# A change to a kernel

A Trainium2 kernel in Tile. Each change is traced through the code before it is run; then its result is given, and at the end why.

## The inputs

From the reference program:

~~~python
D_MODEL = 1024
BATCH = 1
SEQ = 512
DEPTH = 2
HEAD_DIM = 64
GMLP_WIDTH = D_MODEL // 4
GMLP_GROUPS = GMLP_WIDTH // HEAD_DIM
GMLP_CHUNK = 128
DSA_WIDTH = 3 * D_MODEL // 8
DSA_HEADS = DSA_WIDTH // HEAD_DIM
DSA_PATTERNS = ((128, 1), (512, 4), (2048, 16))
DSA_BLOCK = 64
GDN_WIDTH = D_MODEL - GMLP_WIDTH - DSA_WIDTH
GDN_HEADS = GDN_WIDTH // HEAD_DIM
GDN_CONV = 5
GDN_CHUNK = 64
ROT_DIM = HEAD_DIM // 4
ROPE_THETA = 500000.0
N_EXPERTS = 16
D_EXPERT = D_MODEL
EC_CAPACITY = 2
PLE_DIM = 256
NORM_EPS = 1e-6
MASK_VALUE = -1e30
IN_SPLITS = (GMLP_WIDTH, GMLP_WIDTH, DSA_WIDTH, DSA_WIDTH, DSA_WIDTH,
             3 * GDN_WIDTH, GDN_WIDTH, 2 * GDN_HEADS, 2 * GDN_HEADS)
IN_WIDTH = sum(IN_SPLITS)
MIX_WIDTH = GMLP_WIDTH + DSA_WIDTH + GDN_WIDTH
kernel_name = 'hybrid_bidir_encoder_block'
F32 = jnp.float32
~~~

The reference program's inputs, by name, type and shape:

~~~text
x: float32 [1, 512, 1024]
p: float32 [2, 1, 512, 256]
positions: int32 [1, 512]
g_mix: float32 [2, 1024]
w_in: float32 [2, 1024, 3224]
ln_v_g: float32 [2, 4, 64]
ln_v_b: float32 [2, 4, 64]
w_s: float32 [2, 4, 128, 128]
b_s: float32 [2, 4, 128]
q_norm_g: float32 [2, 64]
k_norm_g: float32 [2, 64]
conv_w: float32 [2, 5, 1152]
a_log: float32 [2, 2, 6]
dt_bias: float32 [2, 2, 6]
o_norm_g: float32 [2, 64]
w_out: float32 [2, 1024, 1024]
g_ffn: float32 [2, 1024]
w_router: float32 [2, 1024, 16]
w_e_gate: float32 [2, 16, 1024, 1024]
w_e_up: float32 [2, 16, 1024, 1024]
w_e_down: float32 [2, 16, 1024, 1024]
w_ple: float32 [2, 256, 1024]
g_ple: float32 [2, 1024]
g_ple_gate: float32 [2, 1024]
w_ple_gate: float32 [2, 1024, 1024]
~~~

## The kernel

This version passes the check below. Parts that the changes do not touch are left out, as marked.

~~~python
import math
from collections import deque
from contextlib import ExitStack
from itertools import chain
import numpy as np
import concourse.bass as bass
import concourse.tile as tile
from concourse import mybir
F32 = mybir.dt.float32
F32R = mybir.dt.float32r
I32 = mybir.dt.int32
AF = mybir.ActivationFunctionType
ALU = mybir.AluOpType
AX = mybir.AxisListType
PSUM = bass.MemoryType.PSUM
DRAM = bass.MemoryType.DRAM
D = 1024
S = 512
DEPTH = 2
NT = S // 128
KD = D // 128
# ... lines 22 to 24 left out
NE = 16
CAP = 64
C = 32
NCH = S // C
EPS = 1e-6
THETA = 500000.0
# ... lines 31 to 39 stand in the diff
    r = np.arange(128)
    same = (r[:, None] // C) == (r[None, :] // C)
    loc = r % C
    b = np.arange(C)
    parts = {}
    parts["ident"] = np.eye(128)
    parts["iota"] = np.broadcast_to(np.arange(1, CAP + 1)[None, :], (128, CAP))
    parts["mgt"] = same & (r[:, None] > r[None, :])
    parts["mlt"] = same & (r[:, None] < r[None, :])
# ... lines 49 to 65 stand in the diff
        (np.float32(THETA) ** (-np.arange(8, dtype=np.float32) * np.float32(2.0) / np.float32(16)))[None, :], (128, 8))
    parts["upto"] = r[:, None] <= r[None, :]
    parts["ones"] = np.ones((128, 128))
    off, cols = {}, []
    o = 0
    for k, v in parts.items():
        v = np.asarray(v, np.float32).reshape(128, -1)
        off[k] = (o, v.shape[1])
        cols.append(v)
        o += v.shape[1]
    d = np.abs(r[:, None] - (np.arange(S + 384)[None, :] - 384))
    cnt = (d <= 64).astype(np.int64) + ((d % 4 == 0) & (d <= 256)) + (d % 16 == 0)
    am = np.where(cnt > 0, np.log(np.maximum(cnt, 1)), -1e30).astype(np.float32)
    return np.ascontiguousarray(np.concatenate(cols, 1)), off, am
# ... lines 80 to 90 stand in the diff
    def __init__(self, ctx, tc, A, out, dbg=None, layers=DEPTH, stop=None):
        self.ctx, self.tc, self.nc, self.A, self.out = ctx, tc, tc.nc, A, out
        self.dbg = dbg or {}
        self.layers = layers
        self.stop = stop
        self.halves = None
        self.cp = ctx.enter_context(tc.tile_pool(name="const", bufs=1))
        self.ps = ctx.enter_context(tc.tile_pool(name="ps", bufs=1, space=PSUM))
    def mark(self, label):
        pass
    def tap(self, name, ap):
        if name in self.dbg:
            self.nc.sync.dma_start(self.dbg[name], ap)
    def pb(self, shape, name, dtype=F32):
        return self.ps.tile(shape, dtype, tag="b", name=name, bufs=2)
    def pc(self, shape, name, dtype=F32):
        return self.ps.tile(shape, dtype, tag="c", name=name, bufs=2)
    def pg(self, shape, name, dtype=F32):
        return self.ps.tile(shape, dtype, tag="g", name=name, bufs=4)
    def slot(self, name):
        return self.cp.tile([128, 2048], F32, tag="slot", name=name, bufs=SLOTS)
    def gslot(self, name):
        return self.cp.tile([128, 2048], F32, tag="gslot", name=name, bufs=2)
# ... lines 114 to 121 left out
    def small(self, shape, name, bufs=1):
        return self.sm.tile(shape, F32, tag="s_" + name, name=name, bufs=bufs)
    def cst(self, name):
        o, n = COFF[name]
        return self.const[:, o:o + n] if o < CKEEP else self.mconst[:, o - CKEEP:o - CKEEP + n]
    def ppar(self, l, name):
        o, n = PP[name]
        return self.pp[:, l, o:o + n]
# ... lines 130 to 136 left out
        v.tensor_scalar(x, ss, scale, eps, op0=ALU.mult, op1=ALU.add)
# ... lines 138 to 140 left out
        for _ in range(3):
# ... lines 142 to 149 left out
        v.tensor_scalar(x, ss, scale, eps, op0=ALU.mult, op1=ALU.add)
# ... lines 151 to 153 left out
        for _ in range(3):
# ... lines 155 to 157 left out
        nc, cp, A = self.nc, self.cp, self.A
        self.const = cp.tile([128, CKEEP], F32, name="cst")
        self.ident = self.cst("ident")
# ... lines 161 to 168 left out
        nc, A = self.nc, self.A
# ... lines 170 to 184 left out
        pi = self.cp.tile([128, NT], I32, name="pos_i")
# ... lines 186 to 215 left out
    def split(self, hi, lo, src, scale=1.0):
        self.nc.scalar.activation(rr_(hi), src, AF.Copy, scale=scale)
# ... lines 218 to 222 left out
        ts = slice(t * 128, (t + 1) * 128)
        for half in range(2):
# ... lines 225 to 229 left out
    def wtile(self, src, cols, nk=KD):
        tv = self.slot("w")[:, :nk * cols].rearrange("p (k n) -> p k n", k=nk)
        self.nc.sync.dma_start(tv, src.rearrange("(k p) n -> p k n", p=128))
        return tv
    def wplan(self, specs):
        self.wq, self.wraw = list(specs), []
        self.wload()
    def wload(self, small=False):
        if self.wq:
            src, cols, nk = self.wq.pop(0)
            if small:
                kp = nk // 4
                raw = [self.t(1 + i % 2, [128, kp, cols], "wraw") for i in range(4)]
                for i in range(4):
                    self.nc.sync.dma_start(raw[i], src[i * kp * 128:(i + 1) * kp * 128, :]
                                           .rearrange("(k p) n -> p k n", p=128))
                self.wraw.append((raw, cols, nk))
            else:
                self.wraw.append(([self.wtile(src, cols, nk)], cols, nk))
    def wnext(self, ahead=True, small=False, gain=None, pieces=1, dve=0):
        raw, cols, nk = self.wraw.pop(0)
        n = nk * cols
        if n <= 1024:
            both = self.slot("whl")
            hi, lo = (both[:, i * 1024:i * 1024 + n] for i in range(2))
        else:
            hi, lo = self.slot("whi")[:, :n], self.slot("wlo")[:, :n]
        hi, lo = (a.rearrange("p (k n) -> p k n", k=nk) for a in (hi, lo))
        kp = nk // len(raw)
        for i, w in enumerate(raw):
            ks = slice(i * kp, (i + 1) * kp)
            step = max(kp // pieces, 1)
            for j, k in enumerate(range(0, kp, step)):
                ks = slice(i * kp + k, i * kp + k + step)
                wk = w[:, k:k + step]
                if gain is not None:
                    self.nc.gpsimd.tensor_tensor(wk, wk, gain[:, ks, None].to_broadcast([128, step, cols]), op=ALU.mult)
                self.nc.scalar.activation(rr_(hi[:, ks, :]), wk, AF.Copy)
                e = self.nc.vector if dve and j % dve == dve - 1 else self.nc.gpsimd
                e.tensor_tensor(rr_(lo[:, ks, :]), wk, hi[:, ks, :], op=ALU.subtract)
# ... lines 270 to 275 stand in the diff
        pe.matmul(p, lh, rl, start=False, stop=False)
        pe.matmul(p, ll, rh, start=False, stop=last)
    def proj_tok(self, w, t, name):
        cols = sum(hi.shape[2] for hi, _ in w)
        p = self.pb([128, cols], name)
# ... lines 281 to 286 left out
    def proj_cols(self, p, w, t, ks, k0=0):
        ts = slice(t * 128, (t + 1) * 128)
        for k in ks:
            self.mm3(p, rr_(self.xh[k // 4][:, k % 4, ts]), rr_(self.xl[k // 4][:, k % 4, ts]),
                     w[0][:, k - k0, :], w[1][:, k - k0, :], k == 0, k == KD - 1)
    def mixer(self, l):
        nc, tc, A = self.nc, self.tc, self.A
        with tc.tile_pool(name=f"mix{l}", bufs=1, reuse_waits="tile") as mp:
# ... lines 295 to 297 left out
            self.p2 = lambda shape, name: mp.tile(shape, F32, tag="p2", name=name, bufs=2)
# ... lines 299 to 321 left out
            tv = lambda name: self.slot(name).rearrange("p (k n) -> p k n", k=4)
# ... lines 323 to 334 left out
            wq = self.wnext(ahead=False)
            next(qkv, None)
            self.gdn_inv(l)
            self.gmlp_out(l)
            if l == 0:
                self.trig()
# ... lines 341 to 353 stand in the diff
        def piece(gen):
            nonlocal last
            with ExitStack() as st:
                if last is not None:
                    st.enter_context(self.tc.issue_after(last))
                r = next(gen, None)
# ... lines 360 to 366 left out
    def interleave(self, lead, fill):
        piece, owed = self.in_order(), 0.0
        for _ in range(INIT):
            piece(fill)
        while True:
            r = piece(lead)
            if r is None:
                return
            owed += r
            while owed > OWED:
                r = piece(fill)
                if r is None:
                    break
                owed -= r
# ... lines 381 to 383 left out
        v, act, pe, pool_e = nc.vector, nc.scalar, nc.tensor, nc.gpsimd
        at = [self.slot("att") for _ in range(3)]
# ... lines 386 to 396 left out
        gT = self.small([128, 2], "gT")
        pool_e.tensor_scalar(gT[:, 0:1], self.ppar(l, "qk_g")[:, 0:1], 0.125, None, op0=ALU.mult)
        pool_e.tensor_copy(gT[:, 1:2], self.ppar(l, "qk_g")[:, 1:2])
# ... lines 400 to 439 left out
        self.wload(small=True)
# ... lines 441 to 445 left out
        nc, A = self.nc, self.A
        v, act, pe, pool_e = nc.vector, nc.scalar, nc.tensor, nc.gpsimd
# ... lines 448 to 477 left out
    def gmlp_out(self, l):
# ... lines 479 to 484 left out
        for j in range(2):
# ... lines 486 to 494 left out
            for t in range(NT):
                pe.transpose(pt[:, t, :], ya[:, t, :], self.ident)
            self.split(self.yTa[0][:, j, :], self.yTa[1][:, j, :], pt.rearrange("p t c -> p (t c)"), 0.5)
    def attn_v(self, l, wv):
        self.mark("attn_v")
        for t in range(NT):
            p = self.pb([128, 384], "vp")
# ... lines 502 to 512 stand in the diff
        yb = [self.slot("yTb")[:, :3 * S].rearrange("p (j n) -> p j n", j=3) for _ in range(2)]
        self.yTb = yb
        PTs = {}
        def first(j, t):
            ps = [self.pb([128, S], "sc") for _ in range(2)]
            for half in range(2):
                cs = slice(half * S // 2, (half + 1) * S // 2)
# ... lines 520 to 523 left out
        def softmax(p, t):
# ... lines 525 to 530 left out
            act.activation(P, P, AF.Exp, bias=mx, accum_out=sm_)
            v.reciprocal(sm_, sm_)
            v.tensor_scalar(P, P, sm_, None, op0=ALU.mult)
            return P
        def second(j, t, hp, P):
# ... lines 536 to 542 stand in the diff
            po = self.pc([128, 128], "po")
            for kt in range(NT):
                for hp in range(2):
                    pe.matmul(po[64 * hp:64 * hp + 64, :], self.vat[j][:, kt, hp * 64:hp * 64 + 64],
                              PTs[j, t, hp][:, kt, :], start=(kt == 0), stop=(kt == NT - 1))
            ts = slice(t * 128, (t + 1) * 128)
            self.split(yb[0][:, j, ts], yb[1][:, j, ts], po)
        units = [(j, t) for j in range(3) for t in range(NT)]
        Ps = {}
        for i in range(len(units) + 2):
            self.mark("core")
# ... lines 554 to 568 stand in the diff
        v, act, pe, pool_e = nc.vector, nc.scalar, nc.tensor, nc.gpsimd
        og = self.small([128, 64], "og")
        self.row(og, l, "o_g")
        ad = self.small([128, 2, 12], "ad")
        o = PR["a_log"][0]
        nc.scalar.dma_start(ad, A["pr"][l:l + 1, o:o + 24].to_broadcast([128, 24]))
        gate = self.gate = self.one([128, NT, 384], "gate")
# ... lines 576 to 607 left out
        v.scalar_tensor_tensor(g, u, -1.0, bc12(ea), op0=ALU.mult, op1=ALU.mult)
        self.tap("g", g)
        self.tap("beta", beta)
        gs = self.small([128, 2, NT, 6], "gs")
# ... lines 612 to 651 stand in the diff
            wts = ahead or self.wnext()
            for b in blocks:
                self.mark("qkv")
                part, j = divmod(b, 3)
# ... lines 656 to 661 left out
                raw = self.t(1, [128, S + 4], "raw")
# ... lines 663 to 696 left out
                if b == 6:
                    self.qk_norms(pss, ktok)
                    ahead = self.wnext()
# ... lines 700 to 705 left out
    def qk_norms(self, pss, ktok):
        self.mark("qkv")
        v, pool_e = self.nc.vector, self.nc.gpsimd
        rk = self.rk = self.small([128, NT, 12], "rk")
        nk = self.nk = self.small([128, NT, 6], "nk")
        f = lambda a: a.rearrange("p t g -> p (t g)")
        ssx = self.rsqrt(f(rk), f(pss), 48, 1.0, 4 * EPS)
        v.tensor_tensor(nk, ssx.rearrange("p (t g) -> p t g", t=NT)[:, :, 0:6], rk[:, :, 0:6], op=ALU.mult)
        br = self.br = self.small([128, 2, 32], "br")
        v.memset(br[:, :, 24:32], 0.0)
        for dr in range(2):
# ... lines 717 to 728 stand in the diff
        KQT, g, rk = self.KQT, self.g, self.rk
        AT = self.AT = self.gslot("AT").rearrange("p (d m b) -> p d m b", d=2, m=32)
        pool_e.memset(AT[:, :, 24:32, :], 0.0)
# ... lines 732 to 737 stand in the diff
            for dr in range(2):
                pool_e.tensor_tensor(GC[:, dr], g[:, t, 6 * dr:6 * dr + 6, None].to_broadcast([128, 6, 32]),
                                cm[:, dr, None, :].to_broadcast([128, 6, 32]), op=ALU.mult)
            pD = self.pg([128, 2, 6, 32], "pD")
            for dr in range(2):
                pe.matmul(pD[:, dr], self.cst("mgt") if dr == 0 else self.cst("mlt"), GC[:, dr],
# ... lines 744 to 749 left out
            for hp in range(2):
                pG = self.pg([128, 3, 2, 32], "pG")
                lanes = slice(64 * hp, 64 * hp + 64)
                for j in range(3):
                    for c in range(4):
                        n = 4 * t + c
                        ko = 32 * (n % 2)
                        rhs = KQT[lanes, j, n, :].rearrange("p (two s) -> p two s", two=2)
                        if n % 2:
                            rhs = rhs[:, ::-1, :]
                        pe.matmul(pG[32 * c:32 * c + 32, j], KQT[lanes, j, n, ko:ko + 32], rhs, start=True, stop=True)
                for dr in range(2):
                    Eh = E[:, dr].rearrange("p (j two) b -> p j two b", two=2)[:, :, hp, :]
# ... lines 763 to 768 stand in the diff
        v, act, pe, pool_e = nc.vector, nc.scalar, nc.tensor, nc.gpsimd
        br, AT = self.br, self.AT
        brT = self.small([128, 2, 32], "brT")
        v.transpose(brT, br)
        v.tensor_scalar(brT, brT, -1.0, None, op0=ALU.mult)
        X = self.gslot("X").rearrange("p (c i j) -> p c i j", c=2, i=32)
        for dr in range(2):
# ... lines 776 to 786 left out
    def gdn_inv_T(self, l):
        self.mark("invT")
        v, pe, br, X = self.nc.vector, self.nc.tensor, self.br, self.X
        XT = self.XT = self.gslot("XT").rearrange("p (d m b) -> p d m b", d=2, m=32)
        for dr in range(2):
            Xd = X[:, dr] if dr == 0 else X[:, dr].rearrange("p i j -> p j i")
            v.transpose(XT[:, dr].rearrange("p m t -> p t m"), Xd)
        v.tensor_tensor(XT[:, :, 0:24], XT[:, :, 0:24], br[:, :, 0:24, None].to_broadcast([128, 2, 24, 32]), op=ALU.mult)
# ... lines 795 to 840 stand in the diff
                    pool_e.tensor_tensor(St1, St, DC[:, n, :, :, None].to_broadcast([128, 2, 3, 64]), op=ALU.mult)
# ... lines 842 to 873 stand in the diff
        v, act, pe = nc.vector, nc.scalar, nc.tensor
        o_sum = self.o_sum
        so = self.small([128, NT, 6], "so")
        ro_ = self.small([128, NT, 6], "ro_")
        self.yTc = [self.slot("yTc")[:, :3 * S].rearrange("p (j n) -> p j n", j=3) for _ in range(2)]
        rq = self.rk[:, :, 6:12]
        for t in range(NT):
            sq = self.t(1, [128, 6, 64], "sqo")
            act.activation(sq.rearrange("p h d -> p (h d)"), o_sum[:, t, :], AF.Square)
            v.tensor_reduce(so[:, t, :], sq, axis=AX.X, op=ALU.add)
        v.tensor_tensor(so, so, rq, op=ALU.mult)
        v.tensor_tensor(so, so, rq, op=ALU.mult)
        f = lambda a: a.rearrange("p t g -> p (t g)")
# ... lines 887 to 892 stand in the diff
            pt = self.pc([128, 3, 128], "ycp")
            for j in range(3):
                pe.transpose(pt[:, j, :], o_sum[:, t, j * 128:(j + 1) * 128], self.ident)
            ts = slice(t * 128, (t + 1) * 128)
            self.split(self.yTc[0][:, :, ts], self.yTc[1][:, :, ts], pt)
    def w_out_first(self, l):
        self.new_x()
        self.load_x(range(NT))
        for c0, cols in WO_COLS:
            wh, wl = self.wnext()
            for t in range(NT):
                self.mark("w_out1")
                p = self.pb([128, cols], "op")
                ts = slice(t * 128, (t + 1) * 128)
                for k in range(5):
# ... lines 908 to 910 left out
                    y, kk = (self.yTa, k) if k < 2 else (self.yTb, k - 2)
# ... lines 912 to 915 left out
    def w_out_last(self, l):
        self.mark("w_out2")
        w = self.wo2
        for t in range(NT):
            for half in range(2):
                p = self.pb([128, 512], "op")
                ts = slice(t * 128, (t + 1) * 128)
                for k in range(3):
                    self.mm3(p, rr_(self.yTc[0][:, k, ts]), rr_(self.yTc[1][:, k, ts]), w[half][0][:, k, :],
                             w[half][1][:, k, :], k == 0, k == 2)
                xv = self.x(t)[:, half * 512:half * 512 + 512]
                self.nc.vector.tensor_tensor(xv, p, xv, op=ALU.add)
            if "x_mix" in self.dbg:
                self.nc.sync.dma_start(self.dbg["x_mix"][:, t, :], self.x(t))
    def moe(self, l):
        nc, tc, A = self.nc, self.tc, self.A
# ... lines 932 to 947 stand in the diff
        rs = ep.tile([128, NT], F32, name="rs")
        mc = ep.tile([128, 256], F32, tag="OT", name="mc", bufs=3)
        nc.scalar.dma_start(mc, A["cst"][:, CROUTE:])
        mcr = ep.tile([128, 256], F32R, tag="OT", name="mcr", bufs=3)
        pool_e.tensor_copy(mcr, mc)
# ... lines 953 to 959 left out
        for t in range(NT):
            ts, c1 = slice(t * 128, (t + 1) * 128), slice(t, t + 1)
            act.activation(rr_(hl[:, t, :]), self.x(t), AF.Square, accum_out=ss[:, c1])
            self.rsqrt1(rs[:, c1], ss[:, c1], 1.0 / D, EPS)
            for half in range(2):
                p = self.pc([128, 4, 128], "nt")
                for k in range(4):
                    kk = half * 4 + k
# ... lines 968 to 986 left out
        wk = ep.tile([64, S // 2], F32, tag="OT", name="topk", bufs=3)
# ... lines 988 to 997 left out
        v.tensor_reduce(thr, rev, axis=AX.X, op=ALU.min)
# ... lines 999 to 1008 left out
        pe.matmul(pr, upto, rr_(ge), start=True, stop=False)
# ... lines 1010 to 1015 left out
        slots = ep.tile([128, 2, NT, NE], F32, tag="OT", name="slots", bufs=3)
# ... lines 1017 to 1048 left out
        self.xe, self.OT, self.gsl = {}, {}, {}
        def gather(qd):
            self.mark("gather")
            OH = ep.tile([128, NT, 4, CAP], F32, tag="OH", name="OH", bufs=1)
            for t in range(NT):
                v.tensor_tensor(rr_(OH[:, t]), iota[:, None, :].to_broadcast([128, 4, CAP]),
                                rank[:, t, 4 * qd:4 * qd + 4, None].to_broadcast([128, 4, CAP]), op=ALU.is_equal)
            OHf = rr_(OH.rearrange("p t e s -> p t (e s)"))
            xe = self.gslot("xe").rearrange("p (k n) -> p k n", k=KD)
            for pi in (0, 1):
                self.xe[2 * qd + pi] = xe[:, :, 128 * pi:128 * pi + 128]
            for kp in range(4):
# ... lines 1061 to 1071 stand in the diff
                v.tensor_copy(rr_(affr[:, :, :, 0]), aff)
                v.tensor_tensor(rr_(affr[:, :, :, 1]), aff, affr[:, :, :, 0], op=ALU.subtract)
                v.tensor_copy(rr_(rsr[:, :, 0]), rs)
                v.tensor_tensor(rr_(rsr[:, :, 1]), rs, rsr[:, :, 0], op=ALU.subtract)
            for pi in (2 * qd, 2 * qd + 1):
                s0 = 128 * (pi % 2)
# ... lines 1078 to 1080 left out
                OT = ep.tile([128, NT, 128], F32, tag="OT", name="OT", bufs=3)
# ... lines 1082 to 1090 left out
                gsl = ep.tile([128, 4], F32, tag="gsl", name="gsl", bufs=4)
                v.tensor_reduce(gsl[0:64, 0:1], pgs[0:64, 0:2], axis=AX.X, op=ALU.add)
                v.tensor_reduce(gsl[64:128, 0:1], pgs[64:128, 2:4], axis=AX.X, op=ALU.add)
                v.tensor_reduce(gsl[:, 3:4], pgs[:, 4:6], axis=AX.X, op=ALU.add)
# ... lines 1095 to 1101 stand in the diff
                ring.remove("slot")
# ... lines 1103 to 1122 stand in the diff
                self.mark("experts")
                wt = [etile(ws[ei][q * 256:(q + 1) * 256, :]) for ei in range(2)]
                for k in range(2):
                    kk = q * 2 + k
                    for nh in range(2):
                        for ei in range(2):
                            pe.matmul(pt[nh][64 * ei:64 * ei + 64, :], lhs[:, kk, 64 * ei:64 * ei + 64],
# ... lines 1130 to 1135 left out
        def scatter(pi, yh, yl):
            self.mark("scatter")
            OT = self.OT.pop(pi)
# ... lines 1139 to 1153 left out
        for pi in range(NE // 2):
# ... lines 1155 to 1171 left out
            sg = ep.tile([128, 1024], F32, tag="sg", name="sg", bufs=1)
# ... lines 1173 to 1176 left out
            pU = [self.pg([128, 512], "pUp") for _ in range(2)]
            run(gemm([A["w_e_up"][l, i] for i in es_], xe, pU))
            hid = ep.tile([128, 1024], F32, tag="hid", name="hid", bufs=1)
            hidT = ep.tile([128, KD, 128], F32, tag="hidT", name="hidT", bufs=2)
# ... lines 1181 to 1187 left out
            if pi == 5:
                for part in (hh, hl):
                    for t in range(NT):
                        pool_e.tensor_tensor(self.x(t), self.x(t), part[:, t, :], op=ALU.add)
            self.mark("experts")
            for nh in range(2):
# ... lines 1194 to 1200 stand in the diff
            pY = [self.pg([128, 512], "pY") for _ in range(2)]
            run(gemm([A["w_e_down"][l, i] for i in es_], hidT, pY))
            yh = ep.tile([128, 1024], F32, tag="yh", name="yh", bufs=1)
            yl = ep.tile([128, 1024], F32, tag="yl", name="yl", bufs=1)
            for nh in range(2):
                ns = slice(nh * 512, nh * 512 + 512)
# ... lines 1207 to 1219 left out
        OT = self.OT.pop(pi)
        yh = ep.tile([128, 1024], F32, tag="yh", name="yh", bufs=1)
        yl = ep.tile([128, 1024], F32, tag="yl", name="yl", bufs=1)
        for c in range(4):
            self.mark("experts")
            cs = slice(256 * c, 256 * c + 256)
            pY = self.pg([128, 256], "pY")
            for half in range(2):
                rows = slice(512 * half, 512 * half + 512)
# ... lines 1229 to 1235 stand in the diff
                        pe.matmul(pY[64 * ei:64 * ei + 64, :], hidT[:, 4 * half + k, 64 * ei:64 * ei + 64],
                                  wt[ei][:, k, :], start=(half + k == 0), stop=(half * k == 3))
            act.activation(rr_(yh[:, cs]), pY, AF.Copy, scale=gsl[:, 0:1])
            v.scalar_tensor_tensor(rr_(yl[:, cs]), pY, gsl[:, 0:1], yh[:, cs], op0=ALU.mult, op1=ALU.subtract)
            self.mark("scatter")
# ... lines 1241 to 1246 left out
                junk = ep.tile([128, 256], F32, tag="hid", name="junk", bufs=1)
# ... lines 1248 to 1260 left out
        v.tensor_reduce(ssum, sq2, axis=AX.X, op=ALU.add)
# ... lines 1262 to 1278 left out
                    th = ep.tile([128, 256], F32, tag="OT", name="th5", bufs=3)
# ... lines 1280 to 1302 left out
def layout(inp):
    f = {k: np.asarray(a) for k, a in inp.items()}
    L = DEPTH
    pp = np.concatenate([
        f["conv_w"].reshape(L, 5, 9, 128).transpose(3, 0, 2, 1).reshape(128, L, 45),
# ... lines 1308 to 1314 stand in the diff
    arrays = {
        "x": f["x"], "positions": f["positions"],
        "pT": f["p"][:, 0].transpose(0, 2, 1),
        "w_in": f["w_in"],
# ... lines 1319 to 1325 left out
def kernel(**inputs):
# ... lines 1327 to 1330 left out
    A = {k: nc.dram_tensor(f"in_{k}_dram", a.shape, mybir.dt.from_np(a.dtype), kind="ExternalInput").ap()
# ... lines 1332 to 1337 left out
~~~

## The check

Each version is built for the chip and then run in the instruction-level simulator with its race detector on. The run must end, and the outputs must be finite and agree with the reference within bounds. A version can fail by a data race, a semaphore race, a deadlock, NaN or inf, wrong values, a read of memory that it has not written, or a refusal by the build. The simulator fills memory that was never written with NaN and refuses most reads of bytes that still belong to an earlier tile. Tile gives a tile its slot at its first write; tiles of one tag take their slots in the order in which the code first writes them, while other ready work may be reordered; a deadlock over slots is found when the kernel is built.

## Change 1, to the kernel above

~~~diff
--- before.py
+++ after.py
@@ -31,9 +31,10 @@
 C_AU, C_BQ, C_CQ, C_GATE, C_A = 0, 512, 1664, 2816, 3200
 SLOTS = 12
 P1 = 4
+WX = 5
 OWED = 0.5
 INIT = 3
-FILLS = (1.9, 1.5, 1.1)
+FILLS = (0.5, 1.6, 0.6, 1.5)
 QKV_BLOCKS = ((4, 5), (2, 3), (0, 1), (6, 7), (8,))
 WO_COLS = ((0, 384), (384, 384), (768, 256))
 def shape_constants():
@@ -49,17 +50,11 @@
     parts["cmask"] = np.stack([loc[:, None] <= b[None, :], loc[:, None] >= b[None, :]], 1)
     parts["negm"] = np.stack([np.where(b[None, :] >= loc[:, None], 0.0, -30000.0),
                               np.where(b[None, :] <= loc[:, None], 0.0, -30000.0)], 1)
-    lane = np.arange(64)
-    eg = np.zeros((128, 2, 2, 2, 64))
+    parts["mle"] = same & (r[:, None] <= r[None, :])
+    parts["mge"] = same & (r[:, None] >= r[None, :])
     ci = np.zeros((128, 4, 64))
-    for half in range(2):
-        for par in range(2):
-            inc = (r // C) == (2 * half + par)
-            eg[:, half, 0, par] = inc[:, None] & (loc[:, None] <= lane[None, :] % C)
-            eg[:, half, 1, par] = inc[:, None] & (loc[:, None] >= lane[None, :] % C)
     for c in range(4):
         ci[:, c] = ((r // C) == c)[:, None]
-    parts["egm"] = eg
     parts["cim"] = ci
     parts["bones"] = np.stack([r < 64, r >= 64], 1)
     parts["invf"] = np.broadcast_to(
@@ -80,11 +75,14 @@
 CONST, COFF, AMASK = shape_constants()
 CROUTE = CONST.shape[1] - 256
 CKEEP = 128 + CAP
-PP = {"conv": (0, 45), "b_s": (45, 4), "qk_g": (49, 2), "g_ffn": (51, 8), "g_pg": (59, 8)}
-PPW = 67
+PP = {"conv": (0, 45), "b_s": (45, 4), "qk_g": (49, 2), "g_ffn": (51, 8), "g_pg": (59, 8), "g_exp": (67, 8)}
+PPW = 75
 PR = {"ln_g": (0, 256), "ln_b": (256, 256), "q_g": (512, 64), "k_g": (576, 64), "o_g": (640, 64),
       "a_log": (704, 12), "dt": (716, 12), "g_ple": (728, 1024), "g_mix": (1752, 1024)}
 PRW = 2776
+def every(n, kk):
+    o = 128 * n * (kk // n) + kk % n
+    return slice(o, o + 127 * n + 1, n)
 def rr_(ap):
     return ap.bitcast(F32R)
 class K:
@@ -270,6 +268,27 @@
         if ahead:
             self.wload(small)
         return rr_(hi), rr_(lo)
+    def wv_rows(self):
+        nc, parts = self.nc, []
+        for i in range(2):
+            raw, cols, nk = self.wraw.pop(0)
+            for w in raw:
+                pair = []
+                for _ in range(2):
+                    r = len(parts) * 2 + len(pair)
+                    if r == 15:
+                        tv = self.one([128, 384], "wv15")
+                    else:
+                        if r % 5 == 0:
+                            buf = self.slot("wv")
+                        tv = buf[:, 384 * (r % 5):384 * (r % 5) + 384]
+                    pair.append(tv)
+                nc.scalar.activation(rr_(pair[0]), w[:, 0], AF.Copy)
+                nc.gpsimd.tensor_tensor(rr_(pair[1]), w[:, 0], pair[0], op=ALU.subtract)
+                parts.append([rr_(a) for a in pair])
+            if i == 0:
+                self.wload(small=True)
+        return parts
     def mm3(self, p, lh, ll, rh, rl, first, last):
         pe = self.nc.tensor
         pe.matmul(p, lh, rh, start=first, stop=False)
@@ -341,13 +360,13 @@
             nc.scalar.dma_start(self.amask, A["amask"])
             self.attn_qk(l, wq)
             self.gdn_inv_T(l)
-            wv = [self.wnext(small=True), self.wnext()]
+            self.U1 = self.slot("U1")[:, :NT * 384].rearrange("p (t n) -> p t n", t=NT)
+            wv = self.wv_rows()
             other = chain(self.attn_v(l, wv), self.core(l), self.w_out_first(l))
-            self.interleave(self.gdn_scan(l), other)
+            self.interleave(chain(self.gdn_scan(l), self.gdn_out(l)), other)
             for _ in other:
                 pass
             self.wo2 = [self.wnext() for _ in range(2)]
-            self.gdn_out(l)
         self.w_out_last(l)
     def in_order(self):
         last = None
@@ -502,11 +521,15 @@
             for i in range(2):
                 self.mark("attn_v")
                 for k in (4 * i, 4 * i + 2):
-                    self.proj_cols(p, wv[i], t, range(k, k + 2), 4 * i)
+                    ts = slice(t * 128, (t + 1) * 128)
+                    for kk in (k, k + 1):
+                        self.mm3(p, rr_(self.xh[kk // 4][:, kk % 4, ts]), rr_(self.xl[kk // 4][:, kk % 4, ts]),
+                                 wv[kk][0], wv[kk][1], kk == 0, kk == KD - 1)
                     yield 1.0
                 self.qk_rest()
             for j in range(3):
                 self.nc.scalar.activation(self.vat[j][:, t, :], p[:, 128 * j:128 * j + 128], AF.Copy)
+        self.wload()
     def core(self, l):
         nc, mp = self.nc, self.mp
         v, act, pe = nc.vector, nc.scalar, nc.tensor
@@ -536,7 +559,7 @@
             pt = self.pc([128, NT, 128], "ptp")
             for kt in range(NT):
                 pe.transpose(pt[:, kt, :], P[:, kt * 128:(kt + 1) * 128], self.ident)
-            PT = self.p2([128, NT, 128], "PT")
+            PT = self.t(1 + hp, [128, NT, 128], "PT")
             act.activation(PT, pt, AF.Copy)
             PTs[j, t, hp] = PT
         def third(j, t):
@@ -554,15 +577,15 @@
             if i < len(units):
                 Ps[i] = first(*units[i])
                 yield 1.1
-            if 0 <= i - 2:
-                self.mark("core")
-                third(*units[i - 2])
-                yield 0.9
             if 0 <= i - 1 < len(units):
                 for hp in range(2):
                     self.mark("core")
                     second(*units[i - 1], hp, Ps[i - 1][hp])
                     yield 0.5
+            if 0 <= i - 2:
+                self.mark("core")
+                third(*units[i - 2])
+                yield 0.9
     def gate_decay(self, l):
         self.mark("gate")
         nc, A, mp = self.nc, self.A, self.mp
@@ -612,40 +635,34 @@
         v.tensor_copy(gs[:, 0], g[:, :, 0:6])
         for t in range(NT):
             v.tensor_copy(gs[:, 1, NT - 1 - t, :], g[:, t, 6:12])
-        egm = self.cst("egm").rearrange("p (h d e l) -> p h d e l", h=2, d=2, e=2)
         cim = self.cst("cim").rearrange("p (c l) -> p c l", c=4)
-        pe_all = self.pg([128, 240], "pexp")
-        pEG = pe_all[:, 0:96].rearrange("p (t c h) -> p t c h", t=NT, c=4)
-        pDC = pe_all[:, 96:192].rearrange("p (t c d j) -> p t c d j", t=NT, c=4, d=2)
-        pDD = pe_all[:, 192:240].rearrange("p (d t h) -> p d t h", d=2, t=NT)
-        for half in range(2):
-            for par in range(2):
-                cc = 2 * half + par
-                lanes = slice(64 * half, 64 * half + 64)
-                pe.matmul(pEG[lanes, :, cc, :], egm[:, half, 0, par, :], gs[:, 0], start=True, stop=True)
-                pe.matmul(pEG[lanes, :, 3 - cc, :], egm[:, half, 1, par, :], gs[:, 1], start=True, stop=True)
+        pe_all = self.pg([128, 192], "pexp")
+        pDC = pe_all[:, 0:96].rearrange("p (t c d j) -> p t c d j", t=NT, c=4, d=2)
+        pDD = pe_all[:, 96:192].rearrange("p (i d t h) -> p i d t h", i=2, d=2, t=NT)
         for c in range(4):
             for par in range(2):
                 lanes = slice(64 * par, 64 * par + 64)
                 for dr in range(2):
                     pe.matmul(pDC[lanes, :, 3 - c if dr else c, dr, :], cim[:, c, :], gs[:, dr, :, par::2],
                               start=True, stop=True)
-        pe.matmul(pDD[:, 0], self.cst("mgt"), g[:, :, 0:6], start=True, stop=True)
-        pe.matmul(pDD[:, 1], self.cst("mlt"), g[:, :, 6:12], start=True, stop=True)
-        ex = self.small([128, 240], "ex")
+        for i, masks in enumerate((("mgt", "mlt"), ("mle", "mge"))):
+            for dr in range(2):
+                pe.matmul(pDD[:, i, dr], self.cst(masks[dr]), g[:, :, 6 * dr:6 * dr + 6], start=True, stop=True)
+        ex = self.small([128, 192], "ex")
         act.activation(ex, pe_all, AF.Exp)
-        self.EG = ex[:, 0:96].rearrange("p (n j e) -> p n j e", j=3, e=2)
-        self.DC = ex[:, 96:192].rearrange("p (n d j) -> p n d j", d=2, j=3)
-        self.DD = ex[:, 192:240].rearrange("p (d t h) -> p d t h", d=2, t=NT)
+        self.DC = ex[:, 0:96].rearrange("p (n d j) -> p n d j", d=2, j=3)
+        self.DD, self.DE = (ex[:, 96 + 48 * i:144 + 48 * i].rearrange("p (d t h) -> p d t h", d=2, t=NT)
+                            for i in range(2))
         self.g, self.beta = g, beta
     def gdn_qkv(self, l):
         nc, A, mp = self.nc, self.A, self.mp
         v, act, pe, pool_e = nc.vector, nc.scalar, nc.tensor, nc.gpsimd
-        KQT = self.KQT = self.one([128, 3, NCH, 64], "KQT")
+        KQ = self.KQ = self.one([128, 2, 3, NCH, 64], "KQT")
+        KQT = self.KQT = KQ[:, 0]
         conv = self.ppar(l, "conv").rearrange("p (b k) -> p b k", k=5)
         pss = self.pg([128, NT, 12], "pss")
         vtok = self.vtok = self.one([128, NT, 384], "vtok")
-        ktok = self.gslot("ktok")[:, :NT * 384].rearrange("p (t n) -> p t n", t=NT)
+        ktok = self.ktok = self.one([128, NT, 384], "ktok")
         bones = self.cst("bones")
         late, ahead = [], None
         for blocks in QKV_BLOCKS:
@@ -717,12 +734,11 @@
             v.tensor_tensor(br[:, dr, 0:24].rearrange("p (t h) -> p t h", t=NT), self.beta[:, :, 6 * dr:6 * dr + 6],
                             rk[:, :, 0:6], op=ALU.mult)
             v.tensor_tensor(self.DD[:, dr], self.DD[:, dr], rk[:, :, 0:6], op=ALU.mult)
-        self.kdec = [self.one([128, NT, 6, 64], f"kdec{dr}") for dr in range(2)]
+        self.kd1 = self.one([128, NT, 384], "kd1")
         for t in range(NT):
-            kt = ktok[:, t, :].rearrange("p (h d) -> p h d", h=6)
-            for dr in range(2):
-                pool_e.tensor_tensor(self.kdec[dr][:, t], kt, self.DD[:, dr, t, :, None].to_broadcast([128, 6, 64]),
-                                     op=ALU.mult)
+            heads = lambda a: a[:, t, :].rearrange("p (h d) -> p h d", h=6)
+            pool_e.tensor_tensor(heads(self.kd1), heads(ktok), self.DD[:, 1, t, :, None].to_broadcast([128, 6, 64]),
+                                 op=ALU.mult)
     def gdn_chunk(self, l):
         nc, mp = self.nc, self.mp
         v, act, pe, pool_e = nc.vector, nc.scalar, nc.tensor, nc.gpsimd
@@ -732,6 +748,7 @@
         QKm = self.QKm = self.one([128, 2, 24, 32], "QKm")
         cm = self.cst("cmask").rearrange("p (d b) -> p d b", d=2)
         ng = self.cst("negm").rearrange("p (d b) -> p d b", d=2)
+        cim = self.cst("cim").rearrange("p (c l) -> p c l", c=4)
         for t in range(NT):
             self.mark("chunk")
             GC = self.t(1, [128, 2, 6, 32], "GC")
@@ -763,6 +780,18 @@
                     o = 6 * t + hp
                     v.tensor_tensor(AT[:, dr, o:o + 5:2, :], pG[:, :, 0, :], Eh, op=ALU.mult)
                     v.tensor_tensor(QKm[:, dr, o:o + 5:2, :], pG[:, :, 1, :], Eh, op=ALU.mult)
+            for m in range(2):
+                pT = self.pg([128, 2, 2, 3, 32], "pT")
+                for e in range(2):
+                    for par in range(2):
+                        pe.matmul(pT[64 * par:64 * par + 64, e], cim[:, 2 * m + e, :], GC[:, :, par::2, :],
+                                  start=True, stop=True)
+                ET = self.t(4, [128, 2, 2, 3, 32], "ET")
+                act.activation(ET, pT, AF.Exp)
+                qs = [a[:, :, 4 * t + 2 * m:4 * t + 2 * m + 2, :].rearrange("p j e s -> p j (e s)")
+                      .rearrange("p j (b s) -> p j b s", s=32)[:, :, 1:3, :] for a in (self.KQ[:, 0], self.KQ[:, 1])]
+                for dr in (1, 0):
+                    pool_e.tensor_tensor(qs[dr], qs[0], ET[:, :, dr].rearrange("p e j s -> p j e s"), op=ALU.mult)
     def gdn_inv(self, l):
         self.mark("inv")
         nc, mp = self.nc, self.mp
@@ -795,46 +824,75 @@
     def gdn_scan(self, l):
         nc, mp = self.nc, self.mp
         v, act, pe, pool_e = nc.vector, nc.scalar, nc.tensor, nc.gpsimd
-        KQT, XT, QKm, kdec, vtok, EG, DC = self.KQT, self.XT, self.QKm, self.kdec, self.vtok, self.EG, self.DC
-        o_sum = self.o_sum = self.gslot("o_sum")[:, :NT * 384].rearrange("p (t n) -> p t n", t=NT)
-        fl = lambda a: a.rearrange("p h d -> p (h d)")
-        St, St1 = None, None
+        XT, QKm, vtok, ktok, DC = self.XT, self.QKm, self.vtok, self.ktok, self.DC
+        KQ, kd = self.KQ, [ktok, self.kd1]
+        o1 = self.gslot("o1")[:, :NT * 384].rearrange("p (t n) -> p t n", t=NT)
+        U = [vtok, self.U1]
+        heads = lambda a: a.rearrange("p (h d) -> p h d", h=6)
+        lanes = [slice(64 * par, 64 * par + 64) for par in range(2)]
+        rows = [slice(32 * c, 32 * c + 32) for c in range(4)]
         quad = ((0, 0), (1, 1), (0, 1), (1, 0))
+        def prepare(tl):
+            self.mark("scan")
+            ps = [self.pg([128, 6, 64], "pU") for _ in range(2)]
+            xws = []
+            for dr, p in enumerate(ps):
+                x = XT[:, dr, 6 * tl:6 * tl + 6, :]
+                xw = self.p2([128, 6, 32], "xw")
+                pool_e.tensor_tensor(xw, x, self.DE[:, dr, tl, :, None].to_broadcast([128, 6, 32]), op=ALU.mult)
+                xws.append(xw)
+                for h in range(6):
+                    for r in rows:
+                        pe.matmul(p[r, h, :], x[r, h, :], vtok[r, tl, h * 64:(h + 1) * 64], start=True, stop=True)
+            for dr, p in enumerate(ps):
+                act.activation(heads(U[dr][:, tl, :]), p, AF.Copy)
+            yield
+            self.mark("scan")
+            ps = [self.pg([128, 2, 3, 32], "pW") for _ in rows]
+            for j in range(3):
+                for par in range(2):
+                    h = 2 * j + par
+                    for dr, xw in enumerate(xws):
+                        for c, r in enumerate(rows):
+                            pe.matmul(ps[c][lanes[par], dr, j, :], ktok[r, tl, h * 64:(h + 1) * 64], xw[r, h, :],
+                                      start=True, stop=True)
+            for c, p in enumerate(ps):
+                ko = 32 * (c % 2)
+                act.activation(KQ[:, :, :, 4 * tl + c, ko:ko + 32], p, AF.Copy, scale=-1.0)
+            pool_e.tensor_tensor(heads(ktok[:, tl, :]), heads(ktok[:, tl, :]),
+                                 self.DD[:, 0, tl, :, None].to_broadcast([128, 6, 64]), op=ALU.mult)
+            yield
+        for tl in (0, NT - 1):
+            for _ in prepare(tl):
+                yield FILLS[0]
+        ahead = chain(*(prepare(tl) for tl in range(1, NT - 1)))
+        St = None
         for n in range(NCH):
             self.mark("scan")
+            if n == NCH // 2:
+                self.o_sum = self.gslot("o_sum")[:, :NT * 384].rearrange("p (t n) -> p t n", t=NT)
             c = n % 4
             cur = ((0, n, c, n // 4), (1, NCH - 1 - n, 3 - c, NT - 1 - n // 4))
-            kl = [slice(32 * cc, 32 * cc + 32) for _, _, cc, _ in cur]
-            ql = [slice(32 * (cc ^ 1), 32 * (cc ^ 1) + 32) for _, _, cc, _ in cur]
-            rhs = [vtok[kl[0], cur[0][3], :], vtok[kl[1], cur[1][3], :]]
+            kl = [rows[cc] for _, _, cc, _ in cur]
+            ql = [rows[cc ^ 1] for _, _, cc, _ in cur]
+            u = [heads(U[dr][:, tl, :]) for dr, _, _, tl in cur]
+            pK = [self.pg([128, 3, 64], f"pK{par}") for par in range(2)]
+            vn = u
             if n:
-                pK = [self.pg([128, 3, 64], f"pK{par}") for par in range(2)]
-                for j in range(3):
-                    for par, dr in quad:
-                        _, ch, cc, tl = cur[dr]
-                        o = 64 * (cc // 2)
-                        hp = slice(64 * par, 64 * par + 64)
-                        pe.matmul(pK[par][o:o + 64, j, :], KQT[hp, j, ch, :], St[hp, dr, j, :], start=True, stop=True)
-                tm = self.t(1, [128, 6, 64], "tm")
-                for par in range(2):
-                    v.tensor_tensor(tm.rearrange("p (j e) d -> p j e d", e=2)[:, :, par, :], pK[par],
-                                    EG[:, n, :, par, None].to_broadcast([128, 3, 64]), op=ALU.mult)
-                rr = self.t(2, [128, 384], "rr")
-                for dr, ch, cc, tl in cur:
-                    v.tensor_tensor(rr[kl[dr], :], vtok[kl[dr], tl, :], fl(tm[kl[dr]]), op=ALU.subtract)
-                rhs = [rr[kl[0], :], rr[kl[1], :]]
-                yield FILLS[0]
+                for out, o in ((kl, 0), (ql, 1)):
+                    for j in range(3):
+                        for par, dr in quad:
+                            _, ch, cc, _ = cur[dr]
+                            ko = 32 * (cc % 2 ^ o)
+                            pe.matmul(pK[par][out[dr], j, :], KQ[lanes[par], dr, j, ch, ko:ko + 32],
+                                      St[lanes[par], dr, j, :], start=(j == 0), stop=(j == 2 and not o))
+                new = self.t(3, [128, 6, 64], "vn")
+                vn = [new, new]
+                for dr in range(2):
+                    for par in range(2):
+                        v.tensor_tensor(new[kl[dr], par::2, :], pK[par][kl[dr]], u[dr][kl[dr], par::2, :], op=ALU.add)
+                yield FILLS[1]
                 self.mark("scan")
-            pV = self.pg([128, 6, 64], "pV")
-            for h in range(6):
-                for dr, ch, cc, tl in cur:
-                    pe.matmul(pV[kl[dr], h, :], XT[kl[dr], dr, 6 * tl + h, :],
-                              rhs[dr][:, h * 64:(h + 1) * 64], start=True, stop=True)
-            vn = self.t(3, [128, 6, 64], "vn")
-            for dr in range(2):
-                act.activation(vn[kl[dr]], pV[kl[dr]], AF.Copy)
-            yield FILLS[1]
-            self.mark("scan")
             if n < NCH - 1:
                 St1 = self.t(4, [128, 2, 3, 64], "St")
                 if n:
@@ -842,32 +900,31 @@
                 pS = [self.pg([128, 3, 64], f"pS{dr}") for dr in range(2)]
                 for j in range(3):
                     for par, dr in quad:
-                        _, ch, cc, tl = cur[dr]
-                        pe.matmul(pS[dr][64 * par:64 * par + 64, j, :], kdec[dr][kl[dr], tl, 2 * j + par, :],
-                                  vn[kl[dr], 2 * j + par, :], start=True, stop=True)
+                        tl, h = cur[dr][3], 2 * j + par
+                        pe.matmul(pS[dr][lanes[par], j, :], kd[dr][kl[dr], tl, h * 64:(h + 1) * 64],
+                                  vn[dr][kl[dr], h, :], start=True, stop=True)
                 for dr in range(2):
                     if n:
                         v.tensor_tensor(St1[:, dr], St1[:, dr], pS[dr], op=ALU.add)
                     else:
                         v.tensor_copy(St1[:, dr], pS[dr])
                 St = St1
-            pO = self.pg([128, 6, 64], "pO")
-            for h in range(6):
-                for dr, ch, cc, tl in cur:
-                    pe.matmul(pO[ql[dr], h, :], QKm[kl[dr], dr, 6 * tl + h, :], vn[kl[dr], h, :],
-                              start=True, stop=True)
-            tmp = self.t(2, [128, 384], "tmp") if n >= NCH // 2 else None
-            for dr, ch, cc, tl in cur:
-                od = o_sum[kl[dr], tl, :]
-                if n == 0:
-                    v.tensor_copy(od, fl(pO[ql[dr]]))
-                elif n < NCH // 2:
-                    v.tensor_tensor(od, fl(pO[ql[dr]]), fl(tm[ql[dr]]), op=ALU.add)
-                else:
-                    v.tensor_tensor(tmp[kl[dr], :], fl(pO[ql[dr]]), fl(tm[ql[dr]]), op=ALU.add)
-                    pool_e.tensor_tensor(od, tmp[kl[dr], :], od, op=ALU.add)
+            for j in range(3):
+                for par, dr in quad:
+                    tl, h = cur[dr][3], 2 * j + par
+                    pe.matmul(pK[par][ql[dr], j, :], QKm[kl[dr], dr, 6 * tl + h, :], vn[dr][kl[dr], h, :],
+                              start=(n == 0 and j == 0), stop=(j == 2))
+            for par in range(2):
+                for dr, _, _, tl in cur:
+                    o = heads(o1[:, tl, :])[ql[dr], par::2, :]
+                    if n < NCH // 2:
+                        act.activation(o, pK[par][ql[dr]], AF.Copy)
+                    else:
+                        v.tensor_tensor(heads(self.o_sum[:, tl, :])[kl[dr], par::2, :], pK[par][ql[dr]], o, op=ALU.add)
             yield FILLS[2]
-        self.tap("o_sum", o_sum)
+            if next(ahead, 0) is None:
+                yield FILLS[0]
+        self.tap("o_sum", self.o_sum)
     def gdn_out(self, l):
         self.mark("gdn_out")
         nc, mp = self.nc, self.mp
@@ -887,6 +944,8 @@
         self.rsqrt(f(ro_), f(so), 24, 1.0 / (64 * 64), EPS)
         v.scalar_tensor_tensor(ro_, ro_, 1.0 / 16, rq, op0=ALU.mult, op1=ALU.mult)
         for t in range(NT):
+            yield FILLS[3]
+            self.mark("gdn_out")
             ot = o_sum[:, t, :].rearrange("p (h d) -> p h d", h=6)
             v.tensor_tensor(ot, ot, ro_[:, t, :, None].to_broadcast([128, 6, 64]), op=ALU.mult)
             v.tensor_tensor(o_sum[:, t, :], o_sum[:, t, :], self.gate[:, t, :], op=ALU.mult)
@@ -932,16 +991,16 @@
         v, act, pe, pool_e = nc.vector, nc.scalar, nc.tensor, nc.gpsimd
         self.mark("router")
         ep = self.sm = self.ctx2.enter_context(tc.tile_pool(name=f"moe{l}", bufs=1, reuse_waits="tile"))
-        for tag, kb, bufs in (("wx", 8, 3), ("hid", 4, 1), ("hidT", 4, 2), ("yl", 4, 1), ("sg", 4, 1), ("yh", 4, 1)):
+        for tag, kb, bufs in (("wx", 8, WX), ("hid", 4, 1), ("hidT", 4, 2), ("yl", 4, 1), ("sg", 4, 1), ("yh", 4, 1)):
             for _ in range(bufs):
                 ep.tile([128, 256 * kb], F32, tag=tag, name="place", bufs=bufs)
         hh = ep.tile([128, NT, D], F32, tag="hh", name="hh")
         hl = ep.tile([128, NT, D], F32, tag="hl", name="hl")
         identr = ep.tile([128, 128], F32R, name="identr")
         pool_e.tensor_copy(identr, self.ident)
-        wr = ep.tile([128, KD, NE], F32, name="wr")
+        wr = ep.tile([128, KD, NE], F32, tag="OT", name="wr", bufs=3)
         nc.scalar.dma_start(wr, A["w_router"][l].rearrange("(k p) n -> p k n", p=128))
-        gT = self.ppar(l, "g_ffn")
+        gT, gE = self.ppar(l, "g_ffn"), self.ppar(l, "g_exp")
         pool_e.tensor_tensor(wr, wr, gT[:, :, None].to_broadcast([128, KD, NE]), op=ALU.mult)
         xT = [self.slot("xT").rearrange("p (k n) -> p k n", k=4) for _ in range(2)]
         ss = ep.tile([128, NT], F32, name="ss")
@@ -1061,11 +1120,11 @@
                 self.mark("gather")
                 for kk in (2 * kp, 2 * kp + 1):
                     p = self.pb([128, 4 * CAP], "xep")
-                    ks = slice(kk * 128, (kk + 1) * 128)
+                    ks = every(2, kk)
                     for t in range(NT):
                         pe.matmul(p, rr_(hh[:, t, ks]), OHf[:, t, :], start=(t == 0), stop=False)
                         pe.matmul(p, rr_(hl[:, t, ks]), OHf[:, t, :], start=False, stop=(t == NT - 1))
-                    act.activation(xe[:, kk, :], p, AF.Copy, scale=gT[:, kk:kk + 1])
+                    act.activation(xe[:, kk, :], p, AF.Copy, scale=gE[:, kk:kk + 1])
                 yield
             self.mark("gather")
             if qd == 0:
@@ -1095,7 +1154,7 @@
                 v.tensor_scalar(gsl[:, 1:2], gsl[:, 3:4], 0.5, None, op0=ALU.mult)
                 v.tensor_tensor(gsl[:, 2:3], gsl[:, 1:2], gsl[:, 3:4], op=ALU.mult)
                 self.OT[pi], self.gsl[pi] = OT, gsl
-        ring = deque(["wx"] * 3 + [(("hid", 1), ("hidT", 2)), (("hidT", 2), ("yl", 1)), (("sg", 1), ("yh", 1)), "gslot"]
+        ring = deque(["wx"] * WX + [(("hid", 1), ("hidT", 2)), (("hidT", 2), ("yl", 1)), (("sg", 1), ("yh", 1)), "gslot"]
                      + ["slot"] * SLOTS)
         def taken(n, back=False):
             for _ in range(n):
@@ -1103,20 +1162,18 @@
                 if back:
                     ring.append("slot")
         def etile(src):
+            src = src.rearrange("(p k) n -> p k n", k=2)
             tag = ring.popleft()
             if tag in ("slot", "wx"):
                 ring.append(tag)
             if isinstance(tag, tuple):
                 tv = [ep.tile([128, D], F32, tag=name, name="wy", bufs=bufs) for name, bufs in tag]
                 for k in range(2):
-                    nc.sync.dma_start(tv[k], src[128 * k:128 * k + 128, :])
+                    nc.sync.dma_start(tv[k], src[:, k, :])
                 return tv
-            if tag == "slot":
-                tv = self.wtile(src, D, nk=2)
-            else:
-                tv = (self.gslot("wz") if tag == "gslot" else
-                      ep.tile([128, 2 * D], F32, tag="wx", name="wx", bufs=3)).rearrange("p (k n) -> p k n", k=2)
-                nc.sync.dma_start(tv, src.rearrange("(k p) n -> p k n", p=128))
+            tv = (self.slot("w") if tag == "slot" else self.gslot("wz") if tag == "gslot" else
+                  ep.tile([128, 2 * D], F32, tag="wx", name="wx", bufs=WX)).rearrange("p (k n) -> p k n", k=2)
+            nc.sync.dma_start(tv, src)
             return [tv[:, k, :] for k in range(2)]
         def gemm(ws, lhs, pt):
             for q in range(4):
@@ -1194,7 +1251,7 @@
                 p = self.pc([128, 4, 128], "htp")
                 for k in range(4):
                     kk = nh * 4 + k
-                    pe.transpose(p[:, k, :], hid[:, kk * 128:(kk + 1) * 128], self.ident)
+                    pe.transpose(p[:, k, :], hid[:, every(2 if pi < NE // 2 - 1 else 4, kk)], self.ident)
                 act.activation(hidT[:, nh * 4:nh * 4 + 4, :], p, AF.Copy)
             if pi == NE // 2 - 1:
                 break
@@ -1229,7 +1286,7 @@
                 wt = []
                 for ei in range(2):
                     w = self.half("wd")
-                    nc.sync.dma_start(w, A["w_e_down"][l, es_[ei]][rows, cs].rearrange("(k p) n -> p k n", p=128))
+                    nc.sync.dma_start(w, A["w_e_down"][l, es_[ei]][rows, cs].rearrange("(p k) n -> p k n", k=4))
                     wt.append(w)
                 for k in range(4):
                     for ei in range(2):
@@ -1308,7 +1365,8 @@
         f["b_s"].transpose(2, 0, 1),
         np.tile(np.stack([f["q_norm_g"], f["k_norm_g"]], 2), (1, 2, 1)).transpose(1, 0, 2),
         f["g_ffn"].reshape(L, 8, 128).transpose(2, 0, 1),
-        f["g_ple_gate"].reshape(L, 8, 128).transpose(2, 0, 1)], axis=2)
+        f["g_ple_gate"].reshape(L, 8, 128).transpose(2, 0, 1),
+        f["g_ffn"].reshape(L, 4, 128, 2).transpose(2, 0, 1, 3).reshape(128, L, 8)], axis=2)
     pr = np.concatenate([
         f["ln_v_g"].reshape(L, 256), f["ln_v_b"].reshape(L, 256), f["q_norm_g"], f["k_norm_g"], f["o_norm_g"],
         f["a_log"].reshape(L, 12), f["dt_bias"].reshape(L, 12), f["g_ple"], f["g_mix"]], axis=1)
~~~

### Trace

1. Hunks in order.
- Constants: `WX = 5`, four `FILLS`; masks `mle`, `mge` replace `egm`; `g_exp` at 67..75, `PPW = 75`; `every(n, kk)`.
- `wv_rows`: 16 pieces [128,384] in tag "slot" and `one("wv15")`.
- `mixer`: `U1` in "slot"; `gdn_out` chained after the scan.
- `attn_v`: direct `mm3`, trailing `wload()`.
- `core`: `PT` moves from tag "p2" to `self.t(1 + hp)`; `third` moves after `second`.
- `gate_decay`: `pexp` 192 columns; `DE` new, `EG` gone.
- `gdn_qkv`, `qk_norms`: `KQ` doubled, `ktok` to `one`, `kd1` replaces `kdec`.
- `gdn_chunk`: `pT` in tag "g", `ET`, writes into `KQ`.
- `gdn_scan`: `prepare` (`pU`, `pW`, `xw`), `pK` accumulates, `o1` and `o_sum` in "gslot".
- `moe`: "wx" 5 buffers, `wr` in "OT", strided contraction order; `layout` adds `g_exp`.

2. Does the expert reordering agree? `every(2, 3)` gives o = 257, `slice(257, 512, 2)`: features 256+2p+1. `etile` with `(p k)`, k=2, holds row 256q+2p+k, and q=1, k=1 matches. `g_exp` at [p, 2q+k] is `g_ffn[256q+2p+k]`. `every(4, 7)` gives 515+4p, matching `(p k)`, k=4, half 1, k=3. The orders agree.

3. `wv_rows`: r runs 0..15; new slots at r = 0, 5, 10; highest column 384·5 = 1920 ≤ 2048. `parts[kk]` runs 0..7, assuming nk = 4 and cols = 384, so kp = 1 and `w[:, 0]` is the whole piece. The plan lines are left out. The `wload` count is two before and two after, both raw sets small.

4. Decay on q. `pT[lanes par, e]` = `cim[:, 2m+e].T @ GC[:, :, par::2]` is the in-chunk cumulative g for head 2j+par on 64 lanes; 384 columns fit one bank. Even chunks hold k|q and odd ones q|k (`ko = 32 * (n % 2)`), so blocks 1:3 of a pair are q(even), q(odd), indexed by e. `for dr in (1, 0)` reads `qs[0]` for direction 1 before scaling it in place. The `pG` reads of tile t come earlier in the code. `pT` is contracted over all 128 rows, so one row tile writes the bank.

5. Who writes `KQ[:, 1]`? Its q halves in step 4, its k halves in `prepare` at `ko = 32 * (c % 2)`. When is each tile prepared? Tiles 0 and 3 before the loop. `next(ahead, 0)` at n = 0, 1 completes tile 1 and at n = 2, 3 tile 2. At n = 4 direction 0 needs tile 1 and direction 1 chunk 11, tile 2; both are done. `U[0]` aliases `vtok`, overwritten after both directions' matmuls on that tile; `ktok` is scaled after the `pW` reads. Every read has a writer.

6. `pU` banks. For one bank `p`, `for r in rows: pe.matmul(p[r, h, :], x[r, h, :], vtok[r, ...])` uses four row tiles, row tile r writing partitions r. The Trainium skill, "PSUM — Partial Sum Buffer", states that the collision error was measured for two row tiles writing one bank × quadrant, and warns that different row tiles may not share a bank at once. Here each row tile keeps its own quadrant, so by bank × quadrant there is no overlap; by whole bank it is a residual risk. `pW` has `ps[c]` per row tile, one bank each, which closes it.

7. `pK` flags at n = 1: c = 1, cur = chunks 1 and 14, cc = 1 and 2; kl = quadrants 1, 2; ql = quadrants 0, 3. Each quadrant of `pK[par]` has one group with `start=(j == 0)`; j = 1, 2 land on cleared bits and overwrite. The later `QKm` matmuls with `start=False` add on ql columns whose bits were set. At n = 0 `start=(n == 0 and j == 0)` clears ql = quadrants 1, 2 before use. At n = 15, cc = 3, 0; kl = 3, 0; ql = 2, 1. Accumulation is right on all three trips.

8. Row tiles writing `pK[par]`. The first group has lhsT `KQ[lanes[par], ...]`: row tile partitions 64par..64par+63, K = 64, output quadrant ql[dr]. The second has lhsT `QKm[kl[dr], ...]`: K = 32. At n = 1, `pK[0]` quadrant 0 is written from rows 0..63, then from rows 32..63, which overlap; `pK[0]` quadrant 3 from rows 0..63, then rows 64..95; `pK[1]` quadrant 0 from rows 64..127, then rows 32..63. So two different row tiles write the same bank × quadrant, and the same bytes. Two TensorE instructions get queue order only, which does not suffice across row tiles of one tiling mode; these two, with K = 64 and K = 32, are not of one tiling mode.

9. Does another engine order them? The second group reads `vn[dr][kl[dr], h]`, written by `v.tensor_tensor(new[kl[dr], par::2, :], pK[par][kl[dr]], ...)`. That read shares a bank with the ql writes of `pK[par]`, and Tile serializes a same-bank pair of two engines within a tensor. The ql matmuls precede the VectorE read in the code, so the read waits for them; the `QKm` matmul into `pK[par]` waits for that read through `vn`, head h of the same par. The chain orders step 8's pair in any case. At n = 0 no first group exists, and the two directions write quadrants 1 and 2 from row tiles 0 and 3, the case of step 6.

10. Output placement. Chunk m of direction 0 occurs at n = m, of direction 1 at n = 15−m. At n = 1, `o1[ql, tile 0]` quadrant 0 gets chunk 1 forward; at n = 14 direction 1 has cc = 1, tl = 0, ql = 0, and reads the same rows. Direction 1 at n < 8 fills tiles 3, 2. All rows are written before they are read, and `o_sum` gets each kl once. `in0` is PSUM and `in1` SBUF, both at ql: one PSUM input, legal.

11. Tag "g", 4 buffers: `pU` 2, `pW` 4, `pK` 2 + `pS` 2; each set is released before the next, provided `pss` is freed earlier. Tag "gslot", 2 buffers: AT, X, XT, o1, o_sum. `XT` follows AT's release, `o1` follows X's, and `o_sum` at n = 8 needs XT free, last read in `prepare(2)` at n = 2. No cycle.

12. `PT` lifetime. With `third(i-2)` after `second(i-1)`, two `PT` of each of tags 1 and 2 are live. The buffer count of `self.t` is left out, and the scan no longer uses tags 1 and 2. `gdn_out` uses tag 1 for `sq`, each released by its reduce. Tag 4 holds `St` and `St1`, with `ET` finished earlier. "xw" needs two of "p2", which has 2.

13. Space and slots. Per partition: `KQ` +12 KiB, `ktok` +6, `kd1` 6 against `kdec` 12, `wv15` +1.5, `egm` −2 KiB against +1; "wx" +16 KiB. The totals cannot be formed from the printed lines. In "slot", `U1` is first written before the `wv` release; `wv` takes 3 + `U1` against 4 for hi/lo pairs before. `yTc` now takes two slots while `w_out_first` is live, and its occupancy is unprinted. `wr` in "OT" precedes `mc`, `mcr`: three live in three buffers; the release points are left out.

14. The printed lines show no certain fault. The `QKm` accumulation into `pK[par][ql[dr]]` is ordered behind the first group by the `new[kl[dr], par::2, :]` read. Open risks, in order of meeting: space or slots at build, then four row tiles in one `pU` bank. The forecast is a pass.

Verdict before the run: it passes the check (chance of passing: 66 in 100).

### Result

The version passed the check. It also gave the right result on a Trainium2 chip.

## Why change 1 passed

A near version failed with a data race:

~~~text
PsumBankConflict: PSUM bank conflict (core 0): PE WRITE(pW_2291) and the earlier PE WRITE(pW_2291) both use PSUM bank 7, partitions 0-31, and nothing orders them: the earlier instruction is PE instruction #1141 and engine PE is only synchronized with PE instructions through #1064. PSUM collision: two Tensor Engine matmuls from different row tiles (stationary operands at SBUF partitions 0 and 64, tiling mode 32x64) write the same PSUM bank quadrant (partitions 0-63 and 0-63) without ordering. The PE array runs different row tiles of one tiling mode concurrently; on trn2 this is NRT error 1004 (PSUM_COLLISION) at 4 or more fp32 columns per matmul and silently wrong sums at 1-2 columns.
[cut]
~~~

From that version to this one (the hunks that bear on the fault; 6 others are left out):

~~~diff
--- before.py
+++ after.py
@@ -849,16 +849,15 @@
             yield
             self.mark("scan")
-            for dr, xw in enumerate(xws):
-                ps = [self.pg([128, 2, 3, 32], "pW") for _ in range(2)]
-                for i in range(2):
-                    for j in range(3):
-                        for par, e in quad:
-                            h = 2 * j + par
-                            r = rows[2 * i + e]
-                            pe.matmul(ps[e][lanes[par], i, j, :], ktok[r, tl, h * 64:(h + 1) * 64], xw[r, h, :],
+            ps = [self.pg([128, 2, 3, 32], "pW") for _ in rows]
+            for j in range(3):
+                for par in range(2):
+                    h = 2 * j + par
+                    for dr, xw in enumerate(xws):
+                        for c, r in enumerate(rows):
+                            pe.matmul(ps[c][lanes[par], dr, j, :], ktok[r, tl, h * 64:(h + 1) * 64], xw[r, h, :],
                                       start=True, stop=True)
-                for e, p in enumerate(ps):
-                    act.activation(KQ[dr][:, :, 4 * tl + e:4 * tl + 4:2, 32 * e:32 * e + 32],
-                                   p.rearrange("p i j s -> p j i s"), AF.Copy, scale=-1.0)
+            for c, p in enumerate(ps):
+                ko = 32 * (c % 2)
+                act.activation(KQ[:, :, :, 4 * tl + c, ko:ko + 32], p, AF.Copy, scale=-1.0)
             pool_e.tensor_tensor(heads(ktok[:, tl, :]), heads(ktok[:, tl, :]),
                                  self.DD[:, 0, tl, :, None].to_broadcast([128, 6, 64]), op=ALU.mult)
~~~

The weak place is `pW` in `prepare`. Each matmul takes its stationary operand from `ktok[r, tl, ...]`, a 32-partition row tile chosen by `r`, and writes 64 partitions `lanes[par]`, so all four row tiles write the same quadrants. The line that keeps it right is `ps = [self.pg([128, 2, 3, 32], "pW") for _ in rows]` with `ps[c]` paired to `rows[c]`: one PSUM tile, so one bank, per row tile.

The near version had two tiles, `ps[e]`, and `r = rows[2 * i + e]`. With e = 0, par = 0, i = 0 and i = 1 take the stationary operand from SBUF partitions 0 and 64 and both write partitions 0-63 of `ps[0]`, in different columns. That is the pair in the message: `pW_2291` against itself, tiling mode 32x64, partitions 0 and 64.

The rule is in the message and in the Trainium skill, "PSUM — Partial Sum Buffer": matmuls from different row tiles of one tiling mode that write one bank × quadrant collide, and the page says software must synchronize them. Queue order does not separate them. The page's quoted guide speaks of the whole bank; its measurement and the message speak of the quadrant. `pU` keeps four row tiles in one bank on separate quadrants; the chip run gave the right result with it.

The trace in hindsight. The forecast was right. Step 6 decided it: "`pW` has `ps[c]` per row tile, one bank each", the line the near version lacked. Step 13's "`egm` −2 KiB against +1" recounts: `egm` has 2·2·2·64 = 512 fp32 columns, `mle` and `mge` 256. Step 3 assumed nk = 4 and cols = 384; step 11 relied on `pss` being freed in left-out lines; steps 12 and 13 left the buffer count of `self.t`, the space totals and the "slot" and "OT" release points open. The build and run settle space and slots. The `pU` doubt is settled for the checker, which works by bank × quadrant, and for one chip run.

To carry over. Where a change adds matmuls whose stationary operands start at different SBUF partitions, list for each PSUM tile the row tile and the output quadrants. Two row tiles of one tiling mode writing the same bank × quadrant need separate PSUM tiles or an ordering between them, even when their columns differ.
